# A change to a kernel

A Trainium2 kernel in Tile for eight cores. Each change is traced through the code before it is run; then its result is given, and at the end why.

## The inputs

From the reference program:

~~~python
D_MODEL = 1024
BATCH = 1
SEQ = 256
DEPTH = 2
N_MIXERS = 2
HEAD_DIM = 64
N_HEADS = D_MODEL // HEAD_DIM
ATTN_WIDTH = N_HEADS * HEAD_DIM
ROPE_THETA = 10000.0
NORM_EPS = 1e-6
NSA_KV_HEADS = 2
NSA_GROUP = N_HEADS // NSA_KV_HEADS
NSA_KV_WIDTH = NSA_KV_HEADS * HEAD_DIM
NSA_BRANCHES = 3
CMP_LEN = 32
CMP_STRIDE = 16
CMP_HIDDEN = 256
SLC_LEN = 64
SLC_TOP = 16
WIN_LEN = 512
NSA_IN = ATTN_WIDTH + 6 * NSA_KV_WIDTH + ATTN_WIDTH + NSA_BRANCHES * N_HEADS
SLC_Q_BLOCK = 32
WIN_Q_BLOCK = 128
DIL_PATTERNS = ((128, 1), (512, 4), (2048, 16))
DIL_GROUP_HEADS = (N_HEADS - 2 * (N_HEADS // 3), N_HEADS // 3, N_HEADS // 3)
DIL_IN = 4 * ATTN_WIDTH
DIL_Q_BLOCK = 32
kernel_name = "hybrid_nsa_dilated_adaln_trunk"
_drawn_inputs = setup_float32
def setup_float32(seed: int = 0) -> dict:
    key = jax.random.key(0)
    ks = jax.random.split(key, 16)
    n_a = len(range(0, DEPTH, N_MIXERS))
    n_b = len(range(1, DEPTH, N_MIXERS))
    D = D_MODEL
    def nrm(k, shape, s):
        return jax.random.normal(k, shape, jnp.float32) * s
    return {
        "x": nrm(ks[0], (BATCH, SEQ, D), 1.0),
        "c": nrm(ks[1], (BATCH, D), 1.0),
        "norm_g": 1.0 + nrm(ks[2], (DEPTH, D), 0.05),
        "ada_w": nrm(ks[3], (DEPTH, D, 3 * D), 0.5 * D ** -0.5),
        "ada_b": nrm(ks[4], (DEPTH, 3 * D), 0.02),
        "nsa_w_in": nrm(ks[5], (n_a, D, NSA_IN), D ** -0.5),
        "nsa_pe_k": nrm(ks[6], (n_a, CMP_LEN, HEAD_DIM), 0.1),
        "nsa_pe_v": nrm(ks[7], (n_a, CMP_LEN, HEAD_DIM), 0.1),
        "nsa_ck_w1": nrm(ks[8], (n_a, CMP_LEN * HEAD_DIM, CMP_HIDDEN), (CMP_LEN * HEAD_DIM) ** -0.5),
        "nsa_ck_w2": nrm(ks[9], (n_a, CMP_HIDDEN, HEAD_DIM), CMP_HIDDEN ** -0.5),
        "nsa_cv_w1": nrm(ks[10], (n_a, CMP_LEN * HEAD_DIM, CMP_HIDDEN), (CMP_LEN * HEAD_DIM) ** -0.5),
        "nsa_cv_w2": nrm(ks[11], (n_a, CMP_HIDDEN, HEAD_DIM), CMP_HIDDEN ** -0.5),
        "nsa_w_out": nrm(ks[12], (n_a, ATTN_WIDTH, D), ATTN_WIDTH ** -0.5),
        "dil_w_in": nrm(ks[13], (n_b, D, DIL_IN), D ** -0.5),
        "dil_w_out": nrm(ks[14], (n_b, ATTN_WIDTH, D), ATTN_WIDTH ** -0.5),
        "final_g": 1.0 + nrm(ks[15], (D,), 0.05),
    }
def setup_float32(seed=0):
    import zlib
    import numpy as np
    out = dict(_drawn_inputs(seed))
    spreads = {}
    factors = {'norm_g': 5.12,
     'ada_b': 4.402,
     'nsa_pe_k': 8.0,
     'nsa_pe_v': 8.0,
     'nsa_ck_w1': 4.085,
     'nsa_ck_w2': 4.026}
    for name, (base, spread) in spreads.items():
        noise = np.random.default_rng([zlib.crc32(name.encode()), seed]).standard_normal(out[name].shape)
        drawn = base * np.exp(spread * noise) if base else spread * noise
        out[name] = jnp.asarray(drawn.astype(out[name].dtype))
    for name, factor in factors.items():
        out[name] = (out[name] * factor).astype(out[name].dtype)
    return out
def setup_inputs():
    return {k: jnp.asarray(v).astype(jnp.bfloat16) for k, v in setup_float32(0).items()}
~~~

## The kernel

This version passes the check below. Parts that the changes do not touch are left out, as marked.

~~~python
import numpy as np
import ml_dtypes
import concourse.bass as bass
from concourse import mybir
BF = mybir.dt.bfloat16
FH = mybir.dt.float16
F32 = mybir.dt.float32
FR = mybir.dt.float32r
ACT = mybir.ActivationFunctionType
ALU = mybir.AluOpType
AX = mybir.AxisListType
GROUPS = [list(range(8))]
BIG = -1.0e30
ALL8 = ("core_a", "core_b", "hbm")
IN4 = ("core_b", "hbm")
def input_shard_spec():
    return {
        "ada_w": (None, None, ALL8),
        "ada_b": (None, ALL8),
        "nsa_ck_w1": (None, IN4, None),
        "nsa_cv_w1": (None, IN4, None),
        "nsa_pe_k": (None, IN4, None),
        "nsa_pe_v": (None, IN4, None),
    }
def _bf(a):
    return np.ascontiguousarray(np.asarray(a, np.float32).astype(ml_dtypes.bfloat16))
# ... lines 27 to 84 left out
def kernel(tc, ins, outs):
    nc = tc.nc
    V, S, P, T, SP = nc.vector, nc.scalar, nc.gpsimd, nc.tensor, nc.sync
    dr = {k: nc.inline_tensor(v, name="c_" + k) for k, v in _consts().items()}
    with tc.sbuf_pool(name="sb", bufs=1) as sb, tc.psum_pool(name="ps", bufs=8) as ps, tc.manual_schedule():
        def tl(name, shape, dt=F32):
            return sb.tile(shape, dt, name=name)
        def bank(name, shape, dt=F32):
            return ps.tile(shape, dt, name=name, tag="bank")
        def hold(dst, src):
            V.tensor_copy(dst, src)
        class Hub:
            pass
        hub = Hub()
        def open_hub(outs_):
            hub.outs = outs_
            hub.cm = tc.collective(replica_groups=GROUPS, shared_outs=outs_, sems=len(outs_))
            hub.cc = hub.cm.__enter__()
            hub.n = 0
        def send(dst, src, **kw):
            k = hub.n
            hub.n += 1
            inc = hub.cc.remote_dma_broadcast_einops(dst, src, remote_sem=hub.cc.sems[k], **kw)
            return k, inc, dst
        def recv(tok):
            k, inc, dst = tok
            hub.cc.wait_inc(hub.cc.sems[k], inc, acquire=[dst])
        AGP = dict(repeat="R p f -> S p R f")
        A2A = dict(rearrange="R p S f -> S p R f")
        def mm(out, lhsT, rhs, start, stop, **kw):
            T.matmul(out, lhsT, rhs, start=start, stop=stop, skip_group_check=True, **kw)
# ... lines 116 to 120 left out
        ada = tl("ada", [128, 2, 8, 384], BF)
# ... lines 122 to 124 left out
        wq = tl("wq", [128, 8, 128], BF)
        wv = tl("wv", [128, 8, 262], BF)
# ... lines 127 to 135 left out
        wo0 = tl("wo0", [128, 8, 128], BF)
# ... lines 137 to 139 left out
        wd = tl("wd", [128, 8, 4, 128], BF)
        for t in range(2):
            SP.dma_start(out=x_sb[:, t, :], in_=ins["x"][0, 128 * t:128 * t + 128, :])
        S.dma_start(out=rowc[:], in_=ins["c"][0].rearrange("(c p) -> c p", p=128))
        S.dma_start(out=bfc[:, 0:128], in_=dr["bfc"][:, 0:128])
        def load_ada(l, h0, h1):
            for hh in range(h0, h1):
                SP.dma_start(out=ada[:, l, 2 * hh:2 * hh + 2, :],
                             in_=ins["ada_w"][l, 256 * hh:256 * hh + 256, :].rearrange("(c p) n -> p c n", p=128))
        def cols(off, n):
            return w_in[:, bass.ds(off, n)].rearrange("(c p) n -> p c n", p=128)
# ... lines 151 to 160 left out
        def loads_w1():
# ... lines 162 to 171 left out
            for i in range(2):
                SP.dma_start(out=wv[:, 4 * i:4 * i + 4, 134:262],
                             in_=cols(pid * 128 + 1792, 128)[:, 4 * i:4 * i + 4, :])
            for i in range(2):
                SP.dma_start(out=wv[:, :, 64 * i:64 * i + 64], in_=cols(g4 * 64 + (1024 + 384 + 256 * i), 64))
            SP.dma_start(out=wv[:, :, 128:134], in_=cols(pid * 6 + 2816, 6))
            for i in range(2):
                SP.dma_start(out=w2[:, :, i, :], in_=ins["nsa_ck_w2"][0].rearrange("(c p) d -> p c d", p=128))
            SP.dma_start(out=w2[:, :, 2, :], in_=ins["nsa_cv_w2"][0].rearrange("(c p) d -> p c d", p=128))
        wdl = ins["dil_w_in"][0].rearrange("(c p) (k n) -> p c k n", p=128, k=4)
        def load_wd(ids):
            for i in ids:
                for c in range(0, 8, 4):
                    SP.dma_start(out=wd[:, c:c + 4, i, :], in_=wdl[:, c:c + 4, i, bass.ds(pid * 128, 128)])
        def loads_w2():
            load_ada(1, 0, 4)
            wsrc = ins["nsa_w_out"][0].rearrange("(c p) n -> p c n", p=128)
            for i in range(2):
                SP.dma_start(out=wo0[:, 4 * i:4 * i + 4, :],
                             in_=wsrc[:, 4 * i:4 * i + 4, bass.ds(pid * 128, 128)])
            load_wd((1, 0))
        def loads_w3():
            load_wd((2, 3))
            SP.dma_start(out=corec[:], in_=dr["corec"][bass.ds(pid, 1), :, :].rearrange("a p n -> (a p) n"))
            SP.dma_start(out=selb[:], in_=dr["selb"][:, :].rearrange("p (a b) -> p a b", a=2))
            SP.dma_start(out=repj[:], in_=dr["repj"][:, 0:128])
            SP.dma_start(out=cn[:], in_=dr["repj"][:, 128:144])
            src = ins["dil_w_out"][0].rearrange("(c p) n -> p c n", p=128)
            for c in range(8):
                SP.dma_start(out=wo1[:, c, :], in_=src[:, c, :])
            for j in range(4):
                SP.dma_start(out=fgb[32 * j:32 * j + 32, :],
                             in_=ins["final_g"][256 * j:256 * j + 256].unsqueeze(0).to_broadcast([32, 256]))
        idb = bfc[:, 0:128]
        caus = bfc[:, 128:256]
        causT = bfc[:, 256:384]
        cs_sb = tl("cs_sb", [128, 512])
        cosT = cs_sb[:, 0:256]
        sinT = cs_sb[:, 256:512]
        cmpm = f32c[:].rearrange("p (a t n) -> p a t n", a=2, t=2)
        sel4 = smalls[:, 0:512].rearrange("p (a b) -> p a b", a=4)
        selm = smalls[:, 512:640]
        modall = [tl("mod0", [128, 8, 3]), tl("mod1", [128, 8, 3])]
        evp = tl("evp", [128, 8, 60])
        ozr = tl("ozr", [128, 2, 8, 128], FH)
        evh = tl("evh", [128, 2, 8, 128], BF)
        evl = tl("evl", [128, 8, 256], BF)
        evs = tl("evs", [128, 8, 2])
        xr = tl("xr", [128, 8, 32])
        ozr1 = tl("ozr1", [128, 8, 96], FH)
        evo = tl("evo", [128, 8, 256], BF)
        open_hub([modall[0][:], evp[:], modall[1][:], ozr[:, 0], ozr[:, 1], evh[:, 0], evh[:, 1], evs[:], evl[:],
                  xr[:], ozr1[:], evo[0:64], evo[64:128]])
        fz = tl("fz", [128, 512], BF)
        V.memset(fz[:], 0.0)
        nfill = [0]
        def fill(n):
            nfill[0] += 1
            f = bank("fill%d" % nfill[0], [128, 512])
            for _ in range(n):
                mm(f[:], fz[:, 0:128], fz[:], True, True)
        warm = tl("warm", [128, 2])
        V.memset(warm[:], 0.0)
        S.activation(warm[:, 1:2], warm[:, 0:1], ACT.Exp)
        pidS = S.partition_id()
        pidV = V.partition_id()
        pidT = T.partition_id()
# ... lines 239 to 246 left out
        vaug = tl("vaug", [128, 2, 2, 65], FH)
# ... lines 248 to 252 left out
        ones1 = tl("ones1", [128, 128])
# ... lines 254 to 267 left out
        idf = tl("idf", [128, 128])
        perm = tl("perm", [128, 128])
# ... lines 270 to 293 left out
        ms = tl("ms", [128, 2])
        V.tensor_scalar(ms[:], ss[:, 0:2], 1.0 / 1024.0, 1e-6, ALU.mult, ALU.add)
        V.scalar_tensor_tensor(sc[:, :, 1], sc32[:], 0.5, sc[:, :, 0], ALU.mult, ALU.subtract)
        rstd = tl("rstd", [128, 2])
# ... lines 298 to 303 left out
        A = [tl("A0", [128, 8]), tl("A1", [128, 8])]
        fl = [m[:].rearrange("p r j -> p (r j)") for m in modall]
        m3 = [tl("m30", [128, 3]), tl("m31", [128, 3])]
        def mod_mm(l):
            mp = bank("mp%d" % l, [128, 3, 2])
            for j in range(3):
                mm(mp[:, j, 0:1], rowb[:], idb[0:6, 3 * l + j:3 * l + j + 1], j == 0, False)
            for c in range(8):
                for j in range(3):
                    mm(mp[:, j, :], ada[:, l, c, 128 * j:128 * j + 128], sc[:, c, :], False, c == 7)
            return mp
        def mod_sum(l, mp):
            V.tensor_reduce(m3[l][:], mp[:], axis=AX.X, op=ALU.add)
        def mod_ag(l):
            recv(send(modall[l][:], m3[l][:], **AGP))
        def mod_a(l):
            V.scalar_tensor_tensor(A[l][:], fl[l][:, 8:16], 1.0, gT[:, l, :], ALU.add, ALU.mult)
# ... lines 321 to 337 left out
        hhi = tl("hhi", [128, 8, 256], FH)
        hf = tl("hf", [128, 8, 256], FR)
        wkcf = tl("wkcf", [128, 8, 128], FR)
        wksf = tl("wksf", [128, 8, 128], FR)
        wqf = tl("wqf", [128, 8, 128], FR)
# ... lines 343 to 347 left out
        for cc2 in range(4):
            xh = bank("xh%d" % cc2, [128, 2, 256])
            for c in (2 * cc2, 2 * cc2 + 1):
                for t in range(2):
                    for i in range(2):
                        mm(xh[:, c % 2, 128 * t:128 * t + 128], x_sb[:, t, 128 * c:128 * c + 128],
                           dg[:, t, i, :], (i == 0), (i == 1))
                xhs.append(xh[:, c % 2, :])
        cs_ps = bank("cs_ps", [128, 512])
        mm(cs_ps[:, 0:256], csc[:, 512:640], csc[:, 0:256], True, True)
        mm(cs_ps[:, 256:512], csc[:, 640:768], csc[:, 256:512], True, True)
        order = (0, 2, 1, 3, 4, 6, 5, 7)
        for c in order:
            if (c // 2) % 2:
                V.tensor_scalar(hf[:, c, :], xhs[c], A[0][:, c:c + 1], fl[0][:, c:c + 1], ALU.mult, ALU.add)
            else:
                S.activation(hf[:, c, :], xhs[c], ACT.Identity, bias=fl[0][:, c:c + 1], scale=A[0][:, c:c + 1])
        S.activation(cs_sb[:], cs_ps[:], ACT.Copy)
        for c in range(4):
            V.tensor_copy(hhi[:, c, :], hf[:, c, :])
        pkc = bank("pkc", [128, 256])
        pks = bank("pks", [128, 256])
        pq = bank("pq", [128, 256])
        def proj(o, w, c):
            mm(o[:], w[:, c, :], hf[:, c, :], c == order[0], c == order[-1])
        for c in order:
            proj(pkc, wkcf, c)
        for c in range(8):
            proj(pks, wksf, c)
        for i in range(2):
            S.activation(wqf[:, 4 * i:4 * i + 4], wq[:, 4 * i:4 * i + 4], ACT.Copy)
        kcs = tl("kcs", [128, 2, 240], FH)
        S.activation(kcs[:, 0, 0:232], pkc[:, bass.ds((pidS % 4) * 8, 232)], ACT.Copy)
        V.tensor_tensor(kcs[:, 1, 0:232], pkc[:, bass.ds((pidV % 4) * 8, 232)], kcs[:, 0, 0:232], ALU.subtract)
        x32 = tl("x32", [128, 2, 256])
        rr = tl("rr", [128, 2, 256], FR)
        ta = tl("ta", [128, 2, 256])
        tb = tl("tb", [128, 2, 256])
        S.activation(x32[:, 0, :], pks[:], ACT.Copy)
        P.tensor_tensor(ta[:, 0, :], x32[:, 0, :], cosT, ALU.mult)
        for c in range(4, 8):
            P.tensor_copy(hhi[:, c, :], hf[:, c, :])
        for c in order:
            proj(pq, wqf, c)
        pet_ps = bank("pet_ps", [128, 8], BF)
        T.transpose(pet_ps[:], pe[:], idb[0:8, 0:8])
        peT = tl("peT", [128, 8], BF)
        V.tensor_copy(peT[:], pet_ps[:])
        kx = tl("kx", [128, 256], FR)
        sw = [bank("sw0", [128, 256]), bank("sw1", [128, 256])]
        mm(sw[0][:], perm[:], x32[:, 0, :], True, True)
        S.activation(x32[:, 1, :], pq[:], ACT.Copy)
        q32 = x32[:, 1, :]
        qr = rr[:, 1, :]
        kr = rr[:, 0, :]
        pre_ps = [bank("pre_k", [128, 2, 2, 16]), bank("pre_v", [128, 2, 2, 16])]
        prev = kcs[:].rearrange("p a (n s) -> p a n s", s=16)
        def compress(kv):
            r0 = 64 * kv
            first = True
            for l in range(8):
                for ch in range(2):
                    lw = w1[r0:r0 + 64, l, 128 * ch:128 * ch + 128]
                    mm(pre_ps[kv][:, ch, :, 0:15], lw, prev[r0:r0 + 64, :, 0:15, l], first, l == 7)
                    first = False
                    mm(pre_ps[kv][:, ch, 0, 15:16], lw, peT[r0:r0 + 64, l:l + 1], False, l == 7)
        part = tl("part", [128, 2, 2, 15])
        peb = tl("peb", [128, 2, 2])
        def comp_red(kv):
            V.tensor_reduce(part[:, kv], pre_ps[kv][:, :, :, 0:15].rearrange("p c a n -> p c n a"),
                            axis=AX.X, op=ALU.add)
            V.tensor_copy(peb[:, kv, :], pre_ps[kv][:, :, 0, 15])
        compress(0)
        mm(sw[1][:], perm[:], x32[:, 1, :], True, True)
        compress(1)
        V.tensor_tensor(tb[:, 0, :], sw[0][:], sinT, ALU.mult)
        V.tensor_tensor(rr[:, 0, :], ta[:, 0, :], tb[:, 0, :], ALU.add)
        S.activation(kx[64:128, :], rr[0:64, 0, :], ACT.Copy)
        S.activation(kx[0:64, :], rr[64:128, 0, :], ACT.Copy)
        V.tensor_tensor(ta[:, 1, :], x32[:, 1, :], cosT, ALU.mult)
        V.tensor_tensor(tb[:, 1, :], sw[1][:], sinT, ALU.mult)
        V.tensor_tensor(rr[:, 1, :], ta[:, 1, :], tb[:, 1, :], ALU.add)
        comp_red(0)
        comp_red(1)
        V.tensor_tensor(part[:], part[:], peb[:].unsqueeze(3).to_broadcast([128, 2, 2, 15]), ALU.add)
        hold(ada[0:1, 1, 0, 0:1], part[0:1, 0, 0, 0:1])
        loads_w2()
        tk_evp = send(evp[:], part[:].rearrange("p a b c -> p (a b c)"), **AGP)
        recv(tk_evp)
        def kk(h, b):
            return kr if h == b else kx[:]
        negm = tl("negm", [128, 2, 4], BF)
        def s_max(t, h):
            nk = 128 * (t + 1)
            s = bank("s%d%d" % (t, h), [128, 2, 256])
            hs = slice(64 * h, 64 * h + 64)
            for b in (h, 1 - h):
                mm(s[:, b, 0:nk], qr[hs, 128 * t:128 * t + 128], kk(h, b)[hs, 0:nk], (b == h), False)
            for b in range(2):
                mm(s[:, b, 128 * t:128 * t + 128], idb, caus, False, True)
            V.tensor_reduce(negm[:, t, 2 * h:2 * h + 2], s[:, :, 0:nk], axis=AX.X, op=ALU.max, negate=True)
        pv = bank("pv", [128, 2, 134])
        pz = bank("pz", [128, 256])
        gtt = tl("gtt", [128, 2, 6])
        gt = tl("gt", [128, 2, 6])
        def v_mm(t):
            for c in range(8):
                mm(pv[:, t, :], hhi[:, c, 128 * t:128 * t + 128], wv[:, c, 0:134], c == 0, c == 7)
        s_max(1, 0)
        s_max(1, 1)
        for c in range(4):
            mm(pz[:], wv[:, c, 134:262], hhi[:, c, :], c == 0, c == 7)
        s_max(0, 0)
        for c in range(4, 8):
            mm(pz[:], wv[:, c, 134:262], hhi[:, c, :], c == 0, c == 7)
        s_max(0, 1)
        zt = tl("zt", [128, 256])
        z32 = tl("z32", [128, 256])
        S.activation(zt[:], pz[:], ACT.Tanh, scale=0.5)
        S.activation(z32[:], pz[:], ACT.Copy, scale=0.5)
        v_mm(0)
        nm_ps = bank("nm_ps", [4, 2, 128], BF)
        for t in (1, 0):
            T.transpose(nm_ps[:, t, :], negm[:, t, :], idb)
        V.tensor_copy(nmT[0:4, :], nm_ps[:].rearrange("p t q -> p (t q)"))
        v_mm(1)
        S.activation(gtt[:], pv[:, :, 128:134], ACT.Tanh, scale=0.5)
        S.activation(vaug[:, :, :, 0:64], pv[:, :, 0:128].rearrange("p t (b d) -> p t b d", b=2), ACT.Copy)
        xres = tl("xres", [128, 256])
        gcol = tl("gcol", [128, 1])
        pre = tl("pre", [128, 60])
        pth = tl("pth", [128, 60])
        hid32 = tl("hid32", [128, 60])
        hidh = tl("hidh", [128, 2, 2, 2, 15], FH)
        P0 = tl("P0", [128, 2, 2, 256], FH)
        P1 = tl("P1", [128, 2, 2, 128], FH)
        def scores_0(h, st0):
            hs = slice(64 * h, 64 * h + 64)
            for b in range(2):
                mm(st0[:, b, :], kk(h, b)[hs, 0:128], qr[hs, :], (b == 0), False)
            for b in range(2):
                mm(st0[:, b, 0:128], idb, causT, False, False)
            for b in range(2):
                mm(st0[:, b, :], sel4[:, 2 * h + b, :], nmT[:], False, True)
        def scores_1(h, st1):
            hs = slice(64 * h, 64 * h + 64)
            for b in range(2):
                mm(st1[:, b, :], kk(h, b)[hs, 128:256], qr[hs, 128:256], (b == 0), False)
            for b in range(2):
                mm(st1[:, b, :], idb, causT, False, False)
            for b in range(2):
                mm(st1[:, b, :], sel4[:, 2 * h + b, :], nmT[:, 128:256], False, True)
# ... lines 500 to 504 left out
        scores_1(0, st1A)
        V.tensor_reduce(pre[:], evp[:, bass.ds((pidV // 4) * 4, 4), :].rearrange("p r f -> p f r"), axis=AX.X, op=ALU.add)
        S.activation(pth[:], pre[:], ACT.Tanh, scale=0.5)
        S.activation(P1[:, 0], st1A[:], ACT.Exp, scale=0.125)
        V.scalar_tensor_tensor(hid32[:], pth[:], 1.0, pre[:], ALU.add, ALU.mult)
        hv = hid32[:].rearrange("p (a b c) -> p a b c", a=2, b=2)
        V.tensor_copy(hidh[:, 0], hv)
        V.tensor_tensor(hidh[:, 1], hv, hidh[:, 0], ALU.subtract)
        st0B = bank("st0B", [128, 2, 256])
        st1B = bank("st1B", [128, 2, 128])
        scores_0(1, st0B)
        S.activation(P0[:, 1], st0B[:], ACT.Exp, scale=0.125)
        scores_1(1, st1B)
        S.activation(P1[:, 1], st1B[:], ACT.Exp, scale=0.125)
        kc_ps = bank("kc_ps", [128, 16])
        n = 0
        for ch in range(2):
            for i in range(2):
# ... lines 523 to 529 left out
        for h in range(2):
            V.tensor_scalar(kbd[64 * h:64 * h + 64, h, :], kc_ps[64 * h:64 * h + 64, 0:15], 0.5, None, ALU.mult)
        sc_ps = bank("sc_ps", [128, 2, 2, 15])
        fill(1)
        for t in range(2):
            mm(sc_ps[:, t].rearrange("p h n -> p (h n)"), q32[:, 128 * t:128 * t + 128],
               kbd[:].rearrange("p h n -> p (h n)"), True, True)
        scm = tl("scm", [128, 2, 2, 15])
        mxc = tl("mxc", [128, 2, 2])
        V.tensor_copy(xres[:], xo[:])
        V.tensor_copy(gcol[:], fl[0][:, bass.ds(pidV + 16, 1)])
        V.tensor_tensor(scm[:], sc_ps[:], cmpm[:, 0].unsqueeze(2).to_broadcast([128, 2, 2, 15]), ALU.add)
        V.tensor_reduce(mxc[:], scm[:], axis=AX.X, op=ALU.max)
        V.tensor_tensor(scm[:], scm[:], mxc[:].unsqueeze(3).to_broadcast([128, 2, 2, 15]), ALU.subtract)
        S.activation(scm[:], scm[:], ACT.Exp, scale=0.125)
        V.tensor_scalar(gt[:], gtt[:], 0.5, 0.5, ALU.mult, ALU.add)
        gtv = gt[:].rearrange("p t (h b) -> p t h b", h=2)
        denc = tl("denc", [128, 2, 2])
        V.tensor_reduce(denc[:], scm[:], axis=AX.X, op=ALU.add)
        cfc = tl("cfc", [128, 2, 2])
        V.reciprocal(cfc[:], denc[:])
        V.tensor_tensor(cfc[:], cfc[:], gtv[:, :, :, 0], ALU.mult)
        V.tensor_tensor(cfc[:], cfc[:], cmpm[:, 1, :, 0:1].to_broadcast([128, 2, 2]), ALU.mult)
        V.tensor_tensor(ec[:, :, :, 0:15], scm[:], cfc[:].unsqueeze(3).to_broadcast([128, 2, 2, 15]), ALU.mult)
        for h in range(2):
            V.tensor_scalar(vbd[32 * h:32 * h + 15, 64 * h:64 * h + 64], vc_ps[32 * h:32 * h + 15, :], 0.5, None,
                            ALU.mult)
        mp1 = mod_mm(1)
        mod_sum(1, mp1)
        mod_ag(1)
        V.scalar_tensor_tensor(sz[:], zt[:], 1.0, z32[:], ALU.add, ALU.mult)
        et_ps = bank("et_ps", [64, 2, 128], FH)
        fill(1)
        for t in range(2):
            T.transpose(et_ps[:, t, :], ec[:, t].rearrange("p h n -> p (h n)"), idh[:])
        ecT = tl("ecT", [64, 256], FH)
        S.activation(ecT[:], et_ps[:].rearrange("p t q -> p (t q)"), ACT.Copy)
        ob = [bank("o0", [128, 4, 65]), bank("o1", [128, 4, 65])]
        for t in range(2):
            for b in range(2):
                for h in range(2):
                    mm(ob[t][:, 2 * b + h, :], P0[:, h, b, 128 * t:128 * t + 128], vaug[:, 0, b, :],
                       b == 0 and h == 0, t == 0)
                    if t == 1:
                        mm(ob[t][:, 2 * b + h, :], P1[:, h, b, :], vaug[:, 1, b, :], False, True)
        ozT = tl("ozT", [128, 2, 128], FH)
        om = tl("om", [128, 2, 4, 64], FH)
        cf = tl("cf", [128, 2, 2, 2])
        yT = bank("yT", [128, 256])
        xn = tl("xn", [128, 256])
        sq = tl("sq", [128, 256])
        hs2 = tl("hs2", [128, 2, 256], BF)
        st = tl("st", [128, 2])
        toks = []
        for t in range(2):
            V.reciprocal(cf[:, t], ob[t][:, :, 64].rearrange("p (b h) -> p b h", h=2))
        for t in range(2):
            V.tensor_tensor(cf[:, t], cf[:, t], gtv[:, t, :, 1:3].rearrange("p h b -> p b h"), ALU.mult)
        for t in range(2):
            V.tensor_tensor(om[:, t], ob[t][:, :, 0:64],
                            cf[:, t].rearrange("p b h -> p (b h)").unsqueeze(2).to_broadcast([128, 4, 64]), ALU.mult)
        fill(3)
        for t in range(2):
            ozp = bank("ozp%d" % t, [128, 128])
# ... lines 594 to 599 left out
        a1own = tl("a1own", [128, 1])
        V.tensor_scalar(a1own[:], fl[1][:, bass.ds(pidV + 8, 1)], 1.0, None, ALU.add)
        g1own = tl("g1own", [128, 1])
        V.tensor_copy(g1own[:], gT[:, 1, bass.ds(pidV, 1)])
        V.tensor_tensor(a1own[:], a1own[:], g1own[:], ALU.mult)
        bhl = tl("bhl", [128, 8, 2], BF)
        V.tensor_copy(bhl[:, :, 0], fl[1][:, 0:8])
        V.tensor_tensor(bhl[:, :, 1], fl[1][:, 0:8], bhl[:, :, 0], ALU.subtract)
        bw_ps = bank("bw_ps", [128, 4, 2])
        bw = tl("bw", [128, 4])
        for t in range(2):
            recv(toks[t])
        def bias_mm(ids, first):
            for i in ids:
                for c in range(8):
                    mm(bw_ps[:, i, :], wd[:, c, i, :], bhl[:, c, :], first and i == ids[0] and c == 0, c == 7)
        fill(5)
        stp = bank("stp", [128, 2])
        toks = []
        for t in range(2):
            ts = slice(128 * t, 128 * t + 128)
            for r in range(8):
                mm(yT[:, ts], wo0[:, r, :], ozr[:, t, r, :], r == 0, r == 7)
            V.scalar_tensor_tensor(xn[:, ts], yT[:, ts], gcol[:, 0:1], xres[:, ts], ALU.mult, ALU.add)
            V.tensor_scalar(hs2[:, 0, ts], xn[:, ts], a1own[:, 0:1], None, ALU.mult)
            S.activation(sq[:, ts], xn[:, ts], ACT.Square)
            toks.append(send(evh[:, t], hs2[:, 0, ts], **AGP))
        for t in range(2):
            ts = slice(128 * t, 128 * t + 128)
            mm(stp[:, t:t + 1], sq[:, ts], ones1[:, 0:1], True, True)
            V.scalar_tensor_tensor(hs2[:, 1, ts], xn[:, ts], a1own[:, 0:1], hs2[:, 0, ts], ALU.mult, ALU.subtract)
        V.tensor_copy(st[:], stp[:])
        bias_mm((0, 1), True)
        fill(4)
        toks.append(send(evs[:], st[:], **AGP))
        toks.append(send(evl[:], hs2[:, 1, :], **AGP))
        hold(wd[0:1, 0, 2, 0:1], hs2[0:1, 1, 255:256])
        loads_w3()
        toks.append(send(xr[:], xn[:].rearrange("p (s f) -> p s f", s=8), **A2A))
        for t in range(3):
            recv(toks[t])
        ms1 = tl("ms1", [128, 2])
        V.tensor_reduce(ms1[:], evs[:].rearrange("p r t -> p t r"), axis=AX.X, op=ALU.add)
        V.tensor_scalar(ms1[:], ms1[:], 1.0 / 1024.0, 1e-6, ALU.mult, ALU.add)
        rs1 = tl("rs1", [128, 2])
        P.tensor_tensor(rs1[:], ms1[:], nhalf[:], ALU.pow)
        recv(toks[3])
        pk1 = bank("pk1", [128, 256])
        pq1 = bank("pq1", [128, 256])
        def proj_hi(o, i):
            for c in range(8):
                mm(o[:], wd[:, c, i, :], evh[:, :, c, :], c == 0, False)
        def proj_lo(o, i):
            for c in range(8):
                mm(o[:], wd[:, c, i, :], evl[:, c, :], False, c == 7)
        proj_hi(pk1, 1)
        proj_hi(pq1, 0)
        dgr = tl("dgr", [128, 2, 128])
        for t in range(2):
            V.tensor_scalar(dgr[:, t, :], idf[:], rs1[:, t:t + 1], None, ALU.mult)
        proj_lo(pk1, 1)
        rb_ps = bank("rb_ps", [128, 256])
        mm(rb_ps[:], ones1[:], dgr[:].rearrange("p t q -> p (t q)"), True, True)
        rbc = tl("rbc", [128, 256])
        S.activation(rbc[:], rb_ps[:], ACT.Copy)
        proj_lo(pq1, 0)
        V.tensor_reduce(bw[:, 0:2], bw_ps[:, 0:2, :], axis=AX.X, op=ALU.add)
        u32 = tl("u32", [128, 2, 256])
        y32 = tl("y32", [128, 2, 256])
        ta1 = tl("ta1", [128, 2, 256])
        tb1 = tl("tb1", [128, 2, 256])
        rr1 = tl("rr1", [128, 2, 256], FR)
        V.tensor_tensor(u32[:, 1, :], pk1[:], rbc[:], ALU.mult)
        S.activation(y32[:, 1, :], u32[:, 1, :], ACT.Identity, bias=bw[:, 1:2])
        V.tensor_tensor(u32[:, 0, :], pq1[:], rbc[:], ALU.mult)
        S.activation(y32[:, 0, :], u32[:, 0, :], ACT.Identity, bias=bw[:, 0:1])
        pv1 = bank("pv1", [128, 2, 128])
        pz1 = bank("pz1", [128, 256])
        sw1 = [bank("sw10", [128, 256]), bank("sw11", [128, 256])]
        for c in range(8):
            mm(pv1[:, 0, :], evh[:, 0, c, :], wd[:, c, 2, :], c == 0, c == 7)
        mm(sw1[1][:], perm[:], y32[:, 1, :], True, True)
        for c in range(8):
            mm(pv1[:, 1, :], evh[:, 1, c, :], wd[:, c, 2, :], c == 0, c == 7)
        mm(sw1[0][:], perm[:], y32[:, 0, :], True, True)
        for c in range(8):
            mm(pz1[:], wd[:, c, 3, :], evh[:, :, c, :], c == 0, c == 7)
        bias_mm((2, 3), False)
        P.tensor_tensor(ta1[:, 1, :], y32[:, 1, :], cosT, ALU.mult)
        V.tensor_tensor(tb1[:, 1, :], sw1[1][:], sinT, ALU.mult)
        V.tensor_tensor(ta1[:, 0, :], y32[:, 0, :], cosT, ALU.mult)
        V.tensor_tensor(rr1[:, 1, :], ta1[:, 1, :], tb1[:, 1, :], ALU.add)
        V.tensor_tensor(tb1[:, 0, :], sw1[0][:], sinT, ALU.mult)
        V.tensor_tensor(rr1[:, 0, :], ta1[:, 0, :], tb1[:, 0, :], ALU.add)
        recv(toks[4])
        qr1 = rr1[:, 0, :]
        kr1 = rr1[:, 1, :]
        for t in range(2):
            S.activation(vaug1[:, t, :, 0:64], pv1[:, t, :].rearrange("p (h d) -> p h d", h=2), ACT.Copy,
                         scale=rs1[:, t:t + 1])
        V.tensor_reduce(bw[:, 2:4], bw_ps[:, 2:4, :], axis=AX.X, op=ALU.add)
        bzh = tl("bzh", [128, 1])
        V.tensor_scalar(bzh[:], bw[:, 3:4], 0.5, None, ALU.mult)
        zu = tl("zu", [128, 256])
        V.tensor_tensor(zu[:], pz1[:], rbc[:], ALU.mult)
        zt1 = tl("zt1", [128, 256])
        z321 = tl("z321", [128, 256])
        S.activation(zt1[:], zu[:], ACT.Tanh, scale=0.5, bias=bzh[:, 0:1])
        S.activation(z321[:], zu[:], ACT.Identity, scale=0.5, bias=bzh[:, 0:1])
        mk = corec[:, 0:1536].rearrange("p (a h n) -> p a h n", a=2, h=2)
# ... lines 710 to 766 left out
        V.scalar_tensor_tensor(pay[:, :, 0:32], ozp1[:].rearrange("p (s f) -> p s f", s=8), bw[:, 2:3],
                               sz1[:].rearrange("p (s f) -> p s f", s=8), ALU.add, ALU.mult)
        S.activation(x1n[:], xnat[:], ACT.Copy)
        gp = bank("gp", [8, 128])
        T.transpose(gp[:], fl[1][:, 16:24], idf[:])
        gs = tl("gs", [8, 128])
        S.activation(gs[:], gp[:], ACT.Copy)
        gb = bank("gb", [128, 2, 128])
        for b in range(2):
            mm(gb[:, b, :], selb[:, b, :], gs[:], True, True)
        gateb = tl("gateb", [128, 256])
        S.activation(gateb[:], gb[:].rearrange("p b n -> p (b n)"), ACT.Copy, scale=3.0)
        bm = tl("bm", [128, 128])
        P.tensor_copy(bm[:], bfc[:, 384:512])
        fill(4)
        recv(send(ozr1[:], pay[:], **A2A))
        mn = bank("mn", [32, 2, 16])
        for r in range(8):
# ... lines 785 to 789 left out
        mnb = tl("mnb", [32, 1])
        V.tensor_reduce(mnb[:], mn[:, 0, :], axis=AX.X, op=ALU.min)
        dcn = tl("dcn", [32, 16])
        V.tensor_tensor(dcn[:], mn[:, 1, :], cn[:], ALU.mult)
# ... lines 794 to 834 left out
        toks = [send(evo[64 * i:64 * i + 64], fin[64 * i:64 * i + 64], **AGP) for i in range(2)]
# ... lines 836 to 841 left out
~~~

## The check

Each version is built for the chip and then run in the instruction-level simulator with its race detector on. The run must end, and the outputs must be finite and agree with the reference within bounds. A version can fail by a data race, a semaphore race, a deadlock, NaN or inf, wrong values, a read of memory that it has not written, or a refusal by the build. The simulator fills memory that was never written with NaN and refuses most reads of bytes that still belong to an earlier tile. Tile gives a tile its slot at its first write; tiles of one tag take their slots in the order in which the code first writes them, while other ready work may be reordered; a deadlock over slots is found when the kernel is built.

## Change 1, to the kernel above

~~~diff
--- before.py
+++ after.py
@@ -183,15 +183,16 @@
             for i in ids:
                 for c in range(0, 8, 4):
                     SP.dma_start(out=wd[:, c:c + 4, i, :], in_=wdl[:, c:c + 4, i, bass.ds(pid * 128, 128)])
+        def loads_w2a():
+            load_ada(1, 0, 4)
         def loads_w2():
-            load_ada(1, 0, 4)
             wsrc = ins["nsa_w_out"][0].rearrange("(c p) n -> p c n", p=128)
             for i in range(2):
                 SP.dma_start(out=wo0[:, 4 * i:4 * i + 4, :],
                              in_=wsrc[:, 4 * i:4 * i + 4, bass.ds(pid * 128, 128)])
-            load_wd((1, 0))
+            load_wd((1, 0, 2))
         def loads_w3():
-            load_wd((2, 3))
+            load_wd((3,))
             SP.dma_start(out=corec[:], in_=dr["corec"][bass.ds(pid, 1), :, :].rearrange("a p n -> (a p) n"))
             SP.dma_start(out=selb[:], in_=dr["selb"][:, :].rearrange("p (a b) -> p a b", a=2))
             SP.dma_start(out=repj[:], in_=dr["repj"][:, 0:128])
@@ -214,13 +215,12 @@
         modall = [tl("mod0", [128, 8, 3]), tl("mod1", [128, 8, 3])]
         evp = tl("evp", [128, 8, 60])
         ozr = tl("ozr", [128, 2, 8, 128], FH)
-        evh = tl("evh", [128, 2, 8, 128], BF)
-        evl = tl("evl", [128, 8, 256], BF)
+        evh = tl("evh", [128, 2, 8, 128], FH)
         evs = tl("evs", [128, 8, 2])
         xr = tl("xr", [128, 8, 32])
         ozr1 = tl("ozr1", [128, 8, 96], FH)
         evo = tl("evo", [128, 8, 256], BF)
-        open_hub([modall[0][:], evp[:], modall[1][:], ozr[:, 0], ozr[:, 1], evh[:, 0], evh[:, 1], evs[:], evl[:],
+        open_hub([modall[0][:], evp[:], modall[1][:], ozr[:, 0], ozr[:, 1], evh[:, 0], evh[:, 1], evs[:],
                   xr[:], ozr1[:], evo[0:64], evo[64:128]])
         fz = tl("fz", [128, 512], BF)
         V.memset(fz[:], 0.0)
@@ -363,7 +363,7 @@
             else:
                 S.activation(hf[:, c, :], xhs[c], ACT.Identity, bias=fl[0][:, c:c + 1], scale=A[0][:, c:c + 1])
         S.activation(cs_sb[:], cs_ps[:], ACT.Copy)
-        for c in range(4):
+        for c in range(2):
             V.tensor_copy(hhi[:, c, :], hf[:, c, :])
         pkc = bank("pkc", [128, 256])
         pks = bank("pks", [128, 256])
@@ -374,29 +374,33 @@
             proj(pkc, wkcf, c)
         for c in range(8):
             proj(pks, wksf, c)
-        for i in range(2):
-            S.activation(wqf[:, 4 * i:4 * i + 4], wq[:, 4 * i:4 * i + 4], ACT.Copy)
         kcs = tl("kcs", [128, 2, 240], FH)
-        S.activation(kcs[:, 0, 0:232], pkc[:, bass.ds((pidS % 4) * 8, 232)], ACT.Copy)
-        V.tensor_tensor(kcs[:, 1, 0:232], pkc[:, bass.ds((pidV % 4) * 8, 232)], kcs[:, 0, 0:232], ALU.subtract)
         x32 = tl("x32", [128, 2, 256])
         rr = tl("rr", [128, 2, 256], FR)
         ta = tl("ta", [128, 2, 256])
         tb = tl("tb", [128, 2, 256])
+        kx = tl("kx", [128, 256], FR)
+        sw = [bank("sw0", [128, 256]), bank("sw1", [128, 256])]
+        S.activation(wqf[:, 0:4], wq[:, 0:4], ACT.Copy)
+        S.activation(wqf[:, 4:6], wq[:, 4:6], ACT.Copy)
+        V.tensor_copy(wqf[:, 6:8], wq[:, 6:8])
+        V.tensor_copy(hhi[:, 2, :], hf[:, 2, :])
         S.activation(x32[:, 0, :], pks[:], ACT.Copy)
-        P.tensor_tensor(ta[:, 0, :], x32[:, 0, :], cosT, ALU.mult)
+        for c in order[0:6]:
+            proj(pq, wqf, c)
+        mm(sw[0][:], perm[:], x32[:, 0, :], True, True)
+        for c in order[6:8]:
+            proj(pq, wqf, c)
+        S.activation(kcs[:, 0, 0:232], pkc[:, bass.ds((pidS % 4) * 8, 232)], ACT.Copy)
+        V.tensor_tensor(ta[:, 0, :], x32[:, 0, :], cosT, ALU.mult)
+        V.tensor_tensor(kcs[:, 1, 0:232], pkc[:, bass.ds((pidV % 4) * 8, 232)], kcs[:, 0, 0:232], ALU.subtract)
         for c in range(4, 8):
             P.tensor_copy(hhi[:, c, :], hf[:, c, :])
-        for c in order:
-            proj(pq, wqf, c)
+        P.tensor_copy(hhi[:, 3, :], hf[:, 3, :])
+        S.activation(x32[:, 1, :], pq[:], ACT.Copy)
         pet_ps = bank("pet_ps", [128, 8], BF)
         T.transpose(pet_ps[:], pe[:], idb[0:8, 0:8])
         peT = tl("peT", [128, 8], BF)
-        V.tensor_copy(peT[:], pet_ps[:])
-        kx = tl("kx", [128, 256], FR)
-        sw = [bank("sw0", [128, 256]), bank("sw1", [128, 256])]
-        mm(sw[0][:], perm[:], x32[:, 0, :], True, True)
-        S.activation(x32[:, 1, :], pq[:], ACT.Copy)
         q32 = x32[:, 1, :]
         qr = rr[:, 1, :]
         kr = rr[:, 0, :]
@@ -417,23 +421,18 @@
             V.tensor_reduce(part[:, kv], pre_ps[kv][:, :, :, 0:15].rearrange("p c a n -> p c n a"),
                             axis=AX.X, op=ALU.add)
             V.tensor_copy(peb[:, kv, :], pre_ps[kv][:, :, 0, 15])
+        mm(sw[1][:], perm[:], x32[:, 1, :], True, True)
         compress(0)
-        mm(sw[1][:], perm[:], x32[:, 1, :], True, True)
-        compress(1)
         V.tensor_tensor(tb[:, 0, :], sw[0][:], sinT, ALU.mult)
         V.tensor_tensor(rr[:, 0, :], ta[:, 0, :], tb[:, 0, :], ALU.add)
+        V.tensor_copy(peT[:], pet_ps[:])
         S.activation(kx[64:128, :], rr[0:64, 0, :], ACT.Copy)
         S.activation(kx[0:64, :], rr[64:128, 0, :], ACT.Copy)
         V.tensor_tensor(ta[:, 1, :], x32[:, 1, :], cosT, ALU.mult)
         V.tensor_tensor(tb[:, 1, :], sw[1][:], sinT, ALU.mult)
         V.tensor_tensor(rr[:, 1, :], ta[:, 1, :], tb[:, 1, :], ALU.add)
-        comp_red(0)
-        comp_red(1)
-        V.tensor_tensor(part[:], part[:], peb[:].unsqueeze(3).to_broadcast([128, 2, 2, 15]), ALU.add)
-        hold(ada[0:1, 1, 0, 0:1], part[0:1, 0, 0, 0:1])
-        loads_w2()
-        tk_evp = send(evp[:], part[:].rearrange("p a b c -> p (a b c)"), **AGP)
-        recv(tk_evp)
+        hold(ada[0:1, 1, 0, 0:1], tb[0:1, 1, 0:1])
+        loads_w2a()
         def kk(h, b):
             return kr if h == b else kx[:]
         negm = tl("negm", [128, 2, 4], BF)
@@ -454,25 +453,23 @@
             for c in range(8):
                 mm(pv[:, t, :], hhi[:, c, 128 * t:128 * t + 128], wv[:, c, 0:134], c == 0, c == 7)
         s_max(1, 0)
+        s_max(0, 0)
         s_max(1, 1)
-        for c in range(4):
-            mm(pz[:], wv[:, c, 134:262], hhi[:, c, :], c == 0, c == 7)
-        s_max(0, 0)
-        for c in range(4, 8):
-            mm(pz[:], wv[:, c, 134:262], hhi[:, c, :], c == 0, c == 7)
         s_max(0, 1)
-        zt = tl("zt", [128, 256])
-        z32 = tl("z32", [128, 256])
-        S.activation(zt[:], pz[:], ACT.Tanh, scale=0.5)
-        S.activation(z32[:], pz[:], ACT.Copy, scale=0.5)
-        v_mm(0)
+        compress(1)
         nm_ps = bank("nm_ps", [4, 2, 128], BF)
         for t in (1, 0):
             T.transpose(nm_ps[:, t, :], negm[:, t, :], idb)
         V.tensor_copy(nmT[0:4, :], nm_ps[:].rearrange("p t q -> p (t q)"))
-        v_mm(1)
-        S.activation(gtt[:], pv[:, :, 128:134], ACT.Tanh, scale=0.5)
-        S.activation(vaug[:, :, :, 0:64], pv[:, :, 0:128].rearrange("p t (b d) -> p t b d", b=2), ACT.Copy)
+        comp_red(0)
+        comp_red(1)
+        V.tensor_tensor(part[:], part[:], peb[:].unsqueeze(3).to_broadcast([128, 2, 2, 15]), ALU.add)
+        hold(wo0[0:1, 0, 0:1], part[0:1, 0, 0, 0:1])
+        loads_w2()
+        tk_evp = send(evp[:], part[:].rearrange("p a b c -> p (a b c)"), **AGP)
+        recv(tk_evp)
+        zt = tl("zt", [128, 256])
+        z32 = tl("z32", [128, 256])
         xres = tl("xres", [128, 256])
         gcol = tl("gcol", [128, 1])
         pre = tl("pre", [128, 60])
@@ -516,6 +513,10 @@
         S.activation(P0[:, 1], st0B[:], ACT.Exp, scale=0.125)
         scores_1(1, st1B)
         S.activation(P1[:, 1], st1B[:], ACT.Exp, scale=0.125)
+        for t in range(2):
+            v_mm(t)
+        S.activation(gtt[:], pv[:, :, 128:134], ACT.Tanh, scale=0.5)
+        S.activation(vaug[:, :, :, 0:64], pv[:, :, 0:128].rearrange("p t (b d) -> p t b d", b=2), ACT.Copy)
         kc_ps = bank("kc_ps", [128, 16])
         n = 0
         for ch in range(2):
@@ -530,18 +531,33 @@
         for h in range(2):
             V.tensor_scalar(kbd[64 * h:64 * h + 64, h, :], kc_ps[64 * h:64 * h + 64, 0:15], 0.5, None, ALU.mult)
         sc_ps = bank("sc_ps", [128, 2, 2, 15])
-        fill(1)
+        mp1 = mod_mm(1)
         for t in range(2):
             mm(sc_ps[:, t].rearrange("p h n -> p (h n)"), q32[:, 128 * t:128 * t + 128],
                kbd[:].rearrange("p h n -> p (h n)"), True, True)
         scm = tl("scm", [128, 2, 2, 15])
         mxc = tl("mxc", [128, 2, 2])
+        for c in range(8):
+            mm(pz[:], wv[:, c, 134:262], hhi[:, c, :], c == 0, c == 7)
+        dgr0 = tl("dgr0", [128, 2, 128])
+        rb0_ps = bank("rb0_ps", [128, 256])
+        rbc0 = tl("rbc0", [128, 256])
+        for t in range(2):
+            V.tensor_scalar(dgr0[:, t, :], idf[:], rstd[:, t:t + 1], None, ALU.mult)
+        mm(rb0_ps[:], ones1[:], dgr0[:].rearrange("p t q -> p (t q)"), True, True)
+        inv0 = tl("inv0", [128, 2])
+        V.tensor_tensor(inv0[:], ms[:], rstd[:], ALU.mult)
+        mod_sum(1, mp1)
+        mod_ag(1)
         V.tensor_copy(xres[:], xo[:])
         V.tensor_copy(gcol[:], fl[0][:, bass.ds(pidV + 16, 1)])
         V.tensor_tensor(scm[:], sc_ps[:], cmpm[:, 0].unsqueeze(2).to_broadcast([128, 2, 2, 15]), ALU.add)
         V.tensor_reduce(mxc[:], scm[:], axis=AX.X, op=ALU.max)
         V.tensor_tensor(scm[:], scm[:], mxc[:].unsqueeze(3).to_broadcast([128, 2, 2, 15]), ALU.subtract)
         S.activation(scm[:], scm[:], ACT.Exp, scale=0.125)
+        S.activation(zt[:], pz[:], ACT.Tanh, scale=0.5)
+        S.activation(z32[:], pz[:], ACT.Copy, scale=0.5)
+        S.activation(rbc0[:], rb0_ps[:], ACT.Copy)
         V.tensor_scalar(gt[:], gtt[:], 0.5, 0.5, ALU.mult, ALU.add)
         gtv = gt[:].rearrange("p t (h b) -> p t h b", h=2)
         denc = tl("denc", [128, 2, 2])
@@ -554,9 +570,6 @@
         for h in range(2):
             V.tensor_scalar(vbd[32 * h:32 * h + 15, 64 * h:64 * h + 64], vc_ps[32 * h:32 * h + 15, :], 0.5, None,
                             ALU.mult)
-        mp1 = mod_mm(1)
-        mod_sum(1, mp1)
-        mod_ag(1)
         V.scalar_tensor_tensor(sz[:], zt[:], 1.0, z32[:], ALU.add, ALU.mult)
         et_ps = bank("et_ps", [64, 2, 128], FH)
         fill(1)
@@ -577,8 +590,10 @@
         cf = tl("cf", [128, 2, 2, 2])
         yT = bank("yT", [128, 256])
         xn = tl("xn", [128, 256])
-        sq = tl("sq", [128, 256])
-        hs2 = tl("hs2", [128, 2, 256], BF)
+        sq = tl("sq", [128, 256], BF)
+        hs2 = tl("hs2", [128, 256], FH)
+        onec = tl("onec", [128, 1], BF)
+        V.memset(onec[:], 1.0)
         st = tl("st", [128, 2])
         toks = []
         for t in range(2):
@@ -613,7 +628,7 @@
             for i in ids:
                 for c in range(8):
                     mm(bw_ps[:, i, :], wd[:, c, i, :], bhl[:, c, :], first and i == ids[0] and c == 0, c == 7)
-        fill(5)
+        fill(3)
         stp = bank("stp", [128, 2])
         toks = []
         for t in range(2):
@@ -621,21 +636,28 @@
             for r in range(8):
                 mm(yT[:, ts], wo0[:, r, :], ozr[:, t, r, :], r == 0, r == 7)
             V.scalar_tensor_tensor(xn[:, ts], yT[:, ts], gcol[:, 0:1], xres[:, ts], ALU.mult, ALU.add)
-            V.tensor_scalar(hs2[:, 0, ts], xn[:, ts], a1own[:, 0:1], None, ALU.mult)
+            V.scalar_tensor_tensor(hs2[:, ts], xn[:, ts], a1own[:, 0:1], rbc0[:, ts], ALU.mult, ALU.mult)
             S.activation(sq[:, ts], xn[:, ts], ACT.Square)
-            toks.append(send(evh[:, t], hs2[:, 0, ts], **AGP))
-        for t in range(2):
-            ts = slice(128 * t, 128 * t + 128)
-            mm(stp[:, t:t + 1], sq[:, ts], ones1[:, 0:1], True, True)
-            V.scalar_tensor_tensor(hs2[:, 1, ts], xn[:, ts], a1own[:, 0:1], hs2[:, 0, ts], ALU.mult, ALU.subtract)
+            toks.append(send(evh[:, t], hs2[:, ts], **AGP))
+            if t == 0:
+                bias_mm((0, 1), True)
+        for t in range(2):
+            mm(stp[:, t:t + 1], sq[:, 128 * t:128 * t + 128], onec[:], True, True)
         V.tensor_copy(st[:], stp[:])
-        bias_mm((0, 1), True)
-        fill(4)
         toks.append(send(evs[:], st[:], **AGP))
-        toks.append(send(evl[:], hs2[:, 1, :], **AGP))
-        hold(wd[0:1, 0, 2, 0:1], hs2[0:1, 1, 255:256])
+        hold(wd[0:1, 0, 3, 0:1], st[0:1, 0:1])
         loads_w3()
         toks.append(send(xr[:], xn[:].rearrange("p (s f) -> p s f", s=8), **A2A))
+        V.tensor_reduce(bw[:, 0:2], bw_ps[:, 0:2, :], axis=AX.X, op=ALU.add)
+        bp_ps = bank("bp_ps", [128, 2])
+        mm(bp_ps[:], perm[:], bw[:, 0:2], True, True)
+        bp = tl("bp", [128, 2])
+        V.tensor_copy(bp[:], bp_ps[:])
+        rb1 = tl("rb1", [128, 2, 256])
+        for i in (1, 0):
+            V.tensor_scalar(rb1[:, i, :], cosT, bw[:, i:i + 1], None, ALU.mult)
+            V.scalar_tensor_tensor(rb1[:, i, :], sinT, bp[:, i:i + 1], rb1[:, i, :], ALU.mult, ALU.add)
+        fill(2)
         for t in range(3):
             recv(toks[t])
         ms1 = tl("ms1", [128, 2])
@@ -644,54 +666,49 @@
         rs1 = tl("rs1", [128, 2])
         P.tensor_tensor(rs1[:], ms1[:], nhalf[:], ALU.pow)
         recv(toks[3])
-        pk1 = bank("pk1", [128, 256])
-        pq1 = bank("pq1", [128, 256])
-        def proj_hi(o, i):
-            for c in range(8):
-                mm(o[:], wd[:, c, i, :], evh[:, :, c, :], c == 0, False)
-        def proj_lo(o, i):
-            for c in range(8):
-                mm(o[:], wd[:, c, i, :], evl[:, c, :], False, c == 7)
-        proj_hi(pk1, 1)
-        proj_hi(pq1, 0)
-        dgr = tl("dgr", [128, 2, 128])
-        for t in range(2):
-            V.tensor_scalar(dgr[:, t, :], idf[:], rs1[:, t:t + 1], None, ALU.mult)
-        proj_lo(pk1, 1)
-        rb_ps = bank("rb_ps", [128, 256])
-        mm(rb_ps[:], ones1[:], dgr[:].rearrange("p t q -> p (t q)"), True, True)
-        rbc = tl("rbc", [128, 256])
-        S.activation(rbc[:], rb_ps[:], ACT.Copy)
-        proj_lo(pq1, 0)
-        V.tensor_reduce(bw[:, 0:2], bw_ps[:, 0:2, :], axis=AX.X, op=ALU.add)
-        u32 = tl("u32", [128, 2, 256])
+        p1 = [bank("pq1", [128, 256]), bank("pk1", [128, 256])]
+        pv1 = bank("pv1", [128, 2, 128])
+        pz1 = bank("pz1", [128, 256])
+        sw1 = [bank("sw10", [128, 256]), bank("sw11", [128, 256])]
+        for t in range(2):
+            for i in (1, 0):
+                for c in range(8):
+                    mm(p1[i][:, 128 * t:128 * t + 128], wd[:, c, i, :], evh[:, t, c, :], c == 0, c == 7)
         y32 = tl("y32", [128, 2, 256])
         ta1 = tl("ta1", [128, 2, 256])
         tb1 = tl("tb1", [128, 2, 256])
         rr1 = tl("rr1", [128, 2, 256], FR)
-        V.tensor_tensor(u32[:, 1, :], pk1[:], rbc[:], ALU.mult)
-        S.activation(y32[:, 1, :], u32[:, 1, :], ACT.Identity, bias=bw[:, 1:2])
-        V.tensor_tensor(u32[:, 0, :], pq1[:], rbc[:], ALU.mult)
-        S.activation(y32[:, 0, :], u32[:, 0, :], ACT.Identity, bias=bw[:, 0:1])
-        pv1 = bank("pv1", [128, 2, 128])
-        pz1 = bank("pz1", [128, 256])
-        sw1 = [bank("sw10", [128, 256]), bank("sw11", [128, 256])]
+        dgr = tl("dgr", [128, 2, 128])
+        V.tensor_tensor(rs1[:], rs1[:], inv0[:], ALU.mult)
+        for t in range(2):
+            V.tensor_scalar(dgr[:, t, :], idf[:], rs1[:, t:t + 1], None, ALU.mult)
+        rb_ps = bank("rb_ps", [128, 256])
+        S.activation(y32[:, 1, :], p1[1][:], ACT.Copy)
+        S.activation(y32[:, 0, :], p1[0][:], ACT.Copy)
         for c in range(8):
             mm(pv1[:, 0, :], evh[:, 0, c, :], wd[:, c, 2, :], c == 0, c == 7)
         mm(sw1[1][:], perm[:], y32[:, 1, :], True, True)
+        mm(rb_ps[:], ones1[:], dgr[:].rearrange("p t q -> p (t q)"), True, True)
+        mm(sw1[0][:], perm[:], y32[:, 0, :], True, True)
         for c in range(8):
             mm(pv1[:, 1, :], evh[:, 1, c, :], wd[:, c, 2, :], c == 0, c == 7)
-        mm(sw1[0][:], perm[:], y32[:, 0, :], True, True)
         for c in range(8):
             mm(pz1[:], wd[:, c, 3, :], evh[:, :, c, :], c == 0, c == 7)
         bias_mm((2, 3), False)
-        P.tensor_tensor(ta1[:, 1, :], y32[:, 1, :], cosT, ALU.mult)
-        V.tensor_tensor(tb1[:, 1, :], sw1[1][:], sinT, ALU.mult)
-        V.tensor_tensor(ta1[:, 0, :], y32[:, 0, :], cosT, ALU.mult)
+        rbc = tl("rbc", [128, 256])
+        S.activation(rbc[:], rb_ps[:], ACT.Copy)
+        cosr = tl("cosr", [128, 256])
+        sinr = tl("sinr", [128, 256])
+        V.tensor_tensor(sinr[:], rb_ps[:], sinT, ALU.mult)
+        V.tensor_tensor(cosr[:], rb_ps[:], cosT, ALU.mult)
+        V.tensor_tensor(tb1[:, 1, :], sw1[1][:], sinr[:], ALU.mult)
+        V.tensor_tensor(ta1[:, 1, :], y32[:, 1, :], cosr[:], ALU.mult)
+        P.tensor_tensor(tb1[:, 1, :], tb1[:, 1, :], rb1[:, 1, :], ALU.add)
+        V.tensor_tensor(tb1[:, 0, :], sw1[0][:], sinr[:], ALU.mult)
+        V.tensor_tensor(ta1[:, 0, :], y32[:, 0, :], cosr[:], ALU.mult)
         V.tensor_tensor(rr1[:, 1, :], ta1[:, 1, :], tb1[:, 1, :], ALU.add)
-        V.tensor_tensor(tb1[:, 0, :], sw1[0][:], sinT, ALU.mult)
+        V.tensor_tensor(tb1[:, 0, :], tb1[:, 0, :], rb1[:, 0, :], ALU.add)
         V.tensor_tensor(rr1[:, 0, :], ta1[:, 0, :], tb1[:, 0, :], ALU.add)
-        recv(toks[4])
         qr1 = rr1[:, 0, :]
         kr1 = rr1[:, 1, :]
         for t in range(2):
@@ -778,7 +795,7 @@
         S.activation(gateb[:], gb[:].rearrange("p b n -> p (b n)"), ACT.Copy, scale=3.0)
         bm = tl("bm", [128, 128])
         P.tensor_copy(bm[:], bfc[:, 384:512])
-        fill(4)
+        fill(1)
         recv(send(ozr1[:], pay[:], **A2A))
         mn = bank("mn", [32, 2, 16])
         for r in range(8):
~~~

### Trace

1. The hunks, in order.
 - Loads: `loads_w2a` holds `load_ada(1, 0, 4)`; `loads_w2` now takes `wd` slices 1, 0, 2; `loads_w3` takes slice 3.
 - Hub: `evl` goes, `evh` becomes fp16, and the list of outputs shrinks.
 - `hhi` copies: V does chunks 0 and 1 early and 2 later; P does 4 to 7 and 3.
 - Projection section: `wqf` conversion is split between S and V, `sw[0]` moves into the `pq` loop, `kcs` moves later, `kx` and `sw` are declared earlier, and `V.tensor_copy(peT[:], pet_ps[:])` is removed from its old place.
 - Compress section: `sw[1]` goes before `compress(0)`, the `peT` copy reappears after `rr[:, 0, :]`, `compress(1)` and the `part` send move later, and `hold` changes its target.
 - Scores: `s_max` order changes; `pz`, `v_mm`, `zt` and `z32` move later.
 - Layer 1: `mod_mm(1)` moves earlier; `dgr0`, `rb0_ps`, `rbc0` and `inv0` are new; `hs2` is a single fp16 tile; `sq` and `onec` are bf16; `bp_ps`, `rb1`, `cosr` and `sinr` are new; `fill` counts change.

2. Hub order. The list has modall0, evp, modall1, ozr 0, ozr 1, evh 0, evh 1, evs, xr, ozr1, evo 0, evo 1: 12 entries and 12 semaphores. `send` uses `hub.n` in code order. The `evp` send (index 1) still precedes `mod_ag(1)` (index 2), although both moved. Then come ozr at 3 and 4, evh at 5 and 6, evs at 7, xr at 8, ozr1 at 9 and evo at 10 and 11. Does any receive name a missing token? `toks` now has evh0, evh1, evs, xr; the loop receives 0 to 2 and `recv(toks[3])` takes xr. Removing `recv(toks[4])` is consistent with the shorter list.

3. Loads and holds. `hold(ada[0:1, 1, 0, 0:1], tb[0:1, 1, 0:1])` reads `tb` after its write two V instructions earlier. `hold(wo0...)` reads `part` after the final add. `hold(wd[0:1, 0, 3, 0:1], st...)` touches slice 3, which `load_wd((3,))` then overwrites; `bias_mm((0, 1), True)` reads slices 0 and 1 only. Slice 2 is loaded by `loads_w2` before `pv1` uses it. All four slices have a writer ahead of their reader.

4. `hhi`. Writers are V for 0, 1 and 2, and P for 4 to 7 and then 3. The first readers are now `v_mm`, after `st1B`, and the `pz` loop. All eight chunks are written earlier in the code, and `hf` is complete by then. P touches SBUF only, as the Trainium skill's PSUM page requires of GpSimd.

5. Projection section. The `pq` loop over `order[0:6]` starts at c = 0 with start set; the second loop ends at c = 7 with stop set. `wqf` slices 0:4, 4:6 and 6:8 cover all eight chunks before those loops. `sw[0]` reads `x32[:, 0, :]`, written by S just before. `ta[:, 0, :]` moves from P to V with the same operands. `kcs[:, 1]` reads the PSUM tile `pkc` and the SBUF tile `kcs[:, 0]`: one PSUM input, legal on VectorE.

6. `peT`, the moved producer. Who writes it before its first read? The tile is declared by `peT = tl("peT", [128, 8], BF)` right after the transpose into `pet_ps`. In the old code `V.tensor_copy(peT[:], pet_ps[:])` followed at once. After the change the code order is:
 - `T.transpose(pet_ps[:], pe[:], idb[0:8, 0:8])`
 - `peT = tl(...)`
 - `mm(sw[1][:], perm[:], x32[:, 1, :], True, True)`
 - `compress(0)`
 - `V.tensor_tensor(tb[:, 0, :], sw[0][:], sinT, ALU.mult)`
 - `V.tensor_tensor(rr[:, 0, :], ...)`
 - `V.tensor_copy(peT[:], pet_ps[:])`

7. Does `compress(0)` read `peT` when the call is traced? Its body is plain Python run at the call. With kv = 0, r0 = 0. The first trip, l = 0 and ch = 0, issues the `prev` matmul, then `mm(pre_ps[kv][:, ch, 0, 15:16], lw, peT[r0:r0 + 64, l:l + 1], False, l == 7)`, reading `peT[0:64, 0:1]`. At l = 4 it reads column 4; the last trip reads column 7. Sixteen matmuls in all read rows 0 to 63 across all eight columns, and every one is traced before the copy.

8. Could dependency tracking place the copy first? Tracking follows the traced access history: a read with no earlier writer gets no wait on a producer, and the later copy becomes a write after a read, so it is held behind those matmuls. The copy is therefore ordered after `compress(0)`, and no data race results. `peT` is a tile of its own name, declared at that point, so no omitted line can have written it under that name. The read meets bytes never written.

9. What follows numerically if the read were let through? NaN from `peT` enters `pre_ps[0][:, ch, 0, 15]`, `comp_red(0)` copies it to `peb[:, 0, :]`, and the broadcast add spreads it over `part[:, 0]` and then `evp`. `compress(1)` comes after the copy and reads valid rows 64 to 127. The NaN would be a consequence; the unwritten read comes first.

10. PSUM slots, since a build deadlock would precede the run. New first-write order: the four `xh` banks, `cs_ps`, `pkc`, `pks`, `pq`, then `sw0`, `pet_ps`, `sw1`, `pre_k`, `s10`, `s00`, `s11`, `s01`, `pre_v`, `nm_ps`. The `xh` and `cs_ps` banks are freed by the `hf` and `cs_sb` instructions, earlier on V and S. With `xo` still held, `pq`, `sw0`, `pet_ps`, `sw1` and `pre_k` take those five. `s10`, `s00`, `s11` and `s01` follow the release of `pkc`, `pks`, `pq` and `sw0`, whose last readers precede the score work. `sw0` and `pet_ps` end at V instructions that need only already issued T work. No printed cycle appears.

11. Late banks. `bw_ps`, `pk1`, `pq1`, `pv1`, `sw11`, `rb_ps`, `sw10` and `pz1` make eight. The prior `yT`, `stp`, `bp_ps` and fill banks have all their readers issued ahead, so the pool suffices without a wait on later T work.

12. Remaining operands. `sinr` and `cosr` each read one PSUM tile. The `rb1` additions use SBUF on P and V. The `stp` matmul has bf16 `sq` and `onec`, `onec` being memset first. The scaling is consistent: `hs2` carries `rbc0`, and `rs1` is multiplied by `inv0 = ms * rstd` to undo it. `bias_mm((0, 1), True)` writes its own bank between the `yT` groups, so its start flag clears nothing of theirs.

13. Weighing. Hub order, slots and operand rules close on the printed lines. The one fault is steps 6 to 8, and it is met on every schedule: `compress(0)` reads `peT` with its only writer placed after it. The forecast is a failure by reading unwritten memory, with NaN on the way as the nearest alternative label.

Verdict before the run: it reads memory that it has not written, or goes out of bounds (chance of passing: 3 in 100).

### Result

The version read memory that it had not written, or went out of bounds.

~~~text
concourse.bass_interp.WorkerFailure: Worker process crashed during simulation: 1 (exit code 1), 2 (exit code 1), 3 (exit code 1), 4 (exit code 1), 5 (exit code 1), 6 (exit code 1), 7 (exit code 1), 8 (exit code 1)
Worker 1 raised RuntimeError: Attempt to read data for sbuf tensor peT_413 (id: 83) accessed memory that's uninitialized
(The other workers' errors are in this exception's `raised`, and on stderr.)
~~~

## Trying a fix

Steps 6 to 8 found this fault. The message names `peT_413`, an SBUF tile: `compress(0)` reads `peT[r0:r0 + 64, l:l + 1]` ahead of the only printed writer, `V.tensor_copy(peT[:], pet_ps[:])`. A repair must put that copy back before `compress(0)`.

~~~diff
--- before.py
+++ after.py
@@ -402,4 +402,5 @@
         T.transpose(pet_ps[:], pe[:], idb[0:8, 0:8])
         peT = tl("peT", [128, 8], BF)
+        V.tensor_copy(peT[:], pet_ps[:])
         q32 = x32[:, 1, :]
         qr = rr[:, 1, :]
@@ -426,5 +427,4 @@
         V.tensor_tensor(tb[:, 0, :], sw[0][:], sinT, ALU.mult)
         V.tensor_tensor(rr[:, 0, :], ta[:, 0, :], tb[:, 0, :], ALU.add)
-        V.tensor_copy(peT[:], pet_ps[:])
         S.activation(kx[64:128, :], rr[0:64, 0, :], ACT.Copy)
         S.activation(kx[0:64, :], rr[64:128, 0, :], ACT.Copy)
~~~

The copy now follows the transpose into `pet_ps` and precedes both `compress` calls, so all eight columns of `peT` are written before a matmul reads them. It needs only the transpose, so it adds no cycle and frees the bank of `pet_ps` earlier. The remaining risk is what the early stop hid: the omitted lines, and the values now that `hs2` is one fp16 tile and `sq` is bf16. Chance of passing: 77 in 100.

The patched version passed the check.

The run confirms that `peT` is filled before `compress(0)` reads it, and that the moved banks, the fp16 `hs2` and the bf16 `sq` pass the check in this version; no run tested those hunks alone, and it was not run on a chip. The patch cures the fault. It gives up one placement of change 1: the `tb[:, 0, :]` product and the `rr[:, 0, :]` add now stand behind the `peT` copy on V. The try's "must" is too strict: with the copy left where change 1 put it, moving the call `compress(0)` below it would also put the write first; no run tried that.

## Why change 1 failed

The deciding rule, that a version can fail by a read of memory that it has not written, comes from the check. Before the change the copy stood directly below the declaration of `peT`, ahead of both `compress` calls, and that order alone gave the matmuls a producer to wait for.

A chip would be harmed too, by the code: the column would be multiplied with whatever bytes lay in that slot, and the sums would pass through `peb` and `part` into `evp`.

The trace in hindsight. The forecast was right, and steps 6 to 8 decided it. The result settles the doubt of step 8; step 9's NaN was not seen, because the run stopped at the read. The pass of the patched version bears out steps 10 and 11 as far as its own order goes: with the copy moved up, the kernel builds with no deadlock over slots.

To carry over. When a change moves an instruction that fills a tile further down, look for every read of that tile between the old place and the new one, in the bodies of the helpers called there too.
